# A change to a kernel

A Trainium2 kernel in raw Bass. Each change is traced through the code before it is run; then its result is given, and at the end why.

## The inputs

From the reference program:

~~~python
D_MODEL = 1024
BATCH = 1
SEQ = 256
DEPTH = 1
N_MEM = 256
GDN_HEADS = 4
GDN_DK = 128
GDN_DV = 128
GDN_CONV = 4
GDN_CHUNK = 64
DIFF_HEADS = 4
DIFF_DQK = 64
DIFF_DV = 2 * DIFF_DQK
Q_BLOCK = 128
XA_HEADS = 4
XA_DH = D_MODEL // XA_HEADS
N_EXPERTS = 32
TOP_K = 4
D_FF = D_MODEL
SWIGLU_ALPHA = 1.702
SWIGLU_LIMIT = 7.0
MOE_BLOCK = 128
LN_EPS = 1e-5
RMS_EPS = 1e-6
DEEPNORM_ALPHA = (2 * DEPTH) ** 0.25
DEEPNORM_BETA = (8 * DEPTH) ** -0.25
GDN_QK_W = GDN_HEADS * GDN_DK
GDN_V_W = GDN_HEADS * GDN_DV
DIFF_QK_W = DIFF_HEADS * 2 * DIFF_DQK
DIFF_V_W = DIFF_HEADS * DIFF_DV
MIX_WIDTH = GDN_V_W + DIFF_V_W
IN_SIZES = (GDN_QK_W, GDN_QK_W, GDN_V_W, GDN_V_W, GDN_HEADS, GDN_HEADS, DIFF_QK_W, DIFF_QK_W, DIFF_V_W)
IN_COLS = sum(IN_SIZES)
kernel_name = 'hybrid_gdn_diffattn_memxattn_moe_deepnorm'
~~~

The reference program's inputs, by name, type and shape:

~~~text
x: float32 [1, 256, 1024]
mem: float32 [1, 256, 1024]
w_in: float32 [1, 1024, 3592]
gdn_conv_w: float32 [1, 4, 1, 1536]
gdn_a_log: float32 [1, 4]
gdn_dt_bias: float32 [1, 4]
gdn_norm_w: float32 [1, 128]
diff_lq1: float32 [1, 64]
diff_lk1: float32 [1, 64]
diff_lq2: float32 [1, 64]
diff_lk2: float32 [1, 64]
diff_norm_w: float32 [1, 128]
w_out: float32 [1, 1024, 1024]
ln1_g: float32 [1, 1024]
ln1_b: float32 [1, 1024]
xa_wq: float32 [1, 1024, 1024]
xa_wk: float32 [1, 1024, 1024]
xa_wv: float32 [1, 1024, 1024]
xa_wo: float32 [1, 1024, 1024]
ln2_g: float32 [1, 1024]
ln2_b: float32 [1, 1024]
router_w: float32 [1, 1024, 32]
router_b: float32 [1, 32]
exp_w_gate: float32 [1, 32, 1024, 1024]
exp_b_gate: float32 [1, 32, 1024]
exp_w_up: float32 [1, 32, 1024, 1024]
exp_b_up: float32 [1, 32, 1024]
exp_w_down: float32 [1, 32, 1024, 1024]
exp_b_down: float32 [1, 32, 1024]
ln3_g: float32 [1, 1024]
ln3_b: float32 [1, 1024]
~~~

## The kernel

This version passes the check below. Parts that the changes do not touch are left out, as marked.

~~~python
from contextlib import ExitStack
import numpy as np
import concourse.bass as bass
from concourse import mybir
F32 = mybir.dt.float32
I32 = mybir.dt.int32
ALU = mybir.AluOpType
ACT = mybir.ActivationFunctionType
AX_X = mybir.AxisListType.X
P = 128
D_MODEL = 1024
SEQ = 256
TB = SEQ // P
KC = D_MODEL // P
HALF = D_MODEL // 2
DEPTH = 1
ALPHA = (2 * DEPTH) ** 0.25
LN_EPS = 1e-5
# ... lines 19 to 26 left out
FIRST_LEVEL = 5
# ... lines 28 to 31 left out
NEG = -3.0e38
N_EXPERTS = 32
TOP_K = 4
CAP = 32
# ... lines 36 to 40 left out
K_ID, K_IOTA, K_UT, K_US, K_ONE, K_CM, K_SOLVE = 0, 128, 192, 320, 448, 576, 960
N_CONST = K_SOLVE
S_EYE, S_BLOCK, S_LEVT = 0, 256, 260
N_SOLVE = S_LEVT + P * (LEVELS - FIRST_LEVEL)
K_END = K_SOLVE + N_SOLVE
def constants():
# ... lines 47 to 62 left out
    for level in range(FIRST_LEVEL, LEVELS):
        at = K_SOLVE + S_LEVT + P * (level - FIRST_LEVEL)
# ... lines 65 to 70 left out
def unit_table():
# ... lines 72 to 85 left out
    u += [("U0", "A"), ("U1", "A"), ("WT", "A"), ("sc2_0", "D"), ("sc2_1", "D"), ("S", "A"), ("O0", "A"), ("aT1", "A")]
    u += [("WS", "D"), ("sc3_0", "D"), ("sc3_1", "D"), ("km2", "A"), ("aT2", "A"), ("O1", "A")]
    u += [("km3", "A"), ("aT3", "A"), ("vm0", "A"), ("OD0", "A"), ("OD1", "A"), ("vm1", "A")]
# ... lines 89 to 104 stand in the diff
    return UNIT_AT[name] % 8
def before_in_bank(name):
    return LAST_USE[name] if name in LAST_USE else UNITS[UNIT_AT[name] - 8][0]
def emptied(name):
    at = UNIT_AT[name]
    engine = UNITS[at][1]
    return engine, sum(e == engine for _, e in UNITS[:at + 1])
ATTENTION_LOADS = [
    ("w_in", C_QK, 1024, 0), ("w_in", C_QK, 1024, 1), ("w_in", C_VZ, 1024, 0), ("w_in", C_VZ, 1024, 1),
# ... lines 114 to 126 stand in the diff
    ctx = ExitStack()
    with ctx:
        def sb(name, cols, dt=F32, rows=P):
            return ctx.enter_context(nc.sbuf_tensor(name, [rows, cols], dt))
        def sem(name):
            return ctx.enter_context(nc.semaphore(name))
# ... lines 133 to 147 left out
        (ring, conv_out, sz, memT_mem, mem_mem, km, vm, dqk, dv, lt_mem, kv_mem, xT_mem, ln_mem, m1_mem, at_mem, x_sb,
         tail_mem, conv_in) = (region[n] for n, _ in main_cols)
        odd_slot = {G0: start["conv_out"], U0: start["dqk"], G1: start["memT_mem"], U1: start["km"],
                    D0: start["kv_mem"], D1: start["ln_mem"]}
# ... lines 152 to 158 stand in the diff
        xT = xT_mem[:, :].rearrange("p (k t) -> p k t", k=KC)
        mem3 = mem_mem[:, :].rearrange("p (b n) -> p b n", b=TB)
        memT = memT_mem[:, :].rearrange("p (k t) -> p k t", k=KC)
# ... lines 162 to 164 left out
        def pairs(mem, at, n=PAIRS):
# ... lines 166 to 179 left out
        vm3 = vm[:, :].rearrange("p (b n) -> p b n", b=TB)
# ... lines 181 to 186 left out
        oT = conv_in[:, 0:2048].rearrange("p (k t) -> p k t", k=KC)
        ident = kst[:, K_ID:K_ID + P]
        upper = kst[:, K_UT:K_UT + P]
        strict = kst[:, K_US:K_US + P]
        ones = kst[:, K_ONE:K_ONE + P]
# ... lines 192 to 197 left out
        products = conv_out[:, 1024:1280]
        diag, diag_X, diag_XT = (conv_out[:, 256 * i:256 * (i + 1)].rearrange("p (g c) -> p g c", g=PAIRS) for i in (5, 6, 7))
        ln_g, ln_b = ln_mem[:, 0:D_MODEL], ln_mem[:, D_MODEL:2 * D_MODEL]
        ln3_at = ROLE_SLOT[G0] * SLOT_COLS
        ln3_g, ln3_b = ring[:, ln3_at:ln3_at + D_MODEL], ring[:, ln3_at + D_MODEL:ln3_at + 2 * D_MODEL]
        at = [0]
        def take(n):
            at[0] += n
            return small[:, at[0] - n:at[0]]
        columns = take(80)
        convw = columns[:, 0:48]
        gcol1, bcol1, gcol2, bcol2 = (columns[:, 48 + 8 * i:56 + 8 * i] for i in range(4))
# ... lines 210 to 223 left out
        mv = take(2)
        rstd = take(1)
        bn_fin = [bn, take(12)]
# ... lines 227 to 232 stand in the diff
        rb = take(32)
# ... lines 234 to 240 stand in the diff
            return v.unsqueeze(1).broadcast_to([P, n, k])
        columns_raw = sz[0:80, 0:128]
        lam_raw = vm[:, 0:256]
# ... lines 244 to 248 left out
        ba_pick = dqk[:, 512:520]
        xg_sb, gu_sb = conv_in[:, 0:256], conv_in[:, 512:1024]
        emask = conv_in[0:N_EXPERTS, 512:576]
# ... lines 252 to 257 stand in the diff
        gsel = conv_in[:, 2816:3072].rearrange("p (b c s) -> p b c s", b=TB, c=4)
        gsel_rows = conv_in[:, 2816:3072].rearrange("p (b s) -> p b s", b=TB)
        y_sb = tail_mem[:, 0:512]
        ebias = tail_mem[:, 512:1024].rearrange("p (w n) -> p w n", w=2)
        hT = kst[:, K_UT:K_UT + 256].rearrange("p (j f s) -> p j f s", j=4, f=2)
        selw = kst[:, K_CM + P:K_CM + P + TB * CAP].rearrange("p (b s) -> p b s", b=TB)
        alpha_eye = kst[:, K_CM:K_CM + P]
        bias_raw = m1_mem[0:2 * N_EXPERTS, :].rearrange("p (w c j) -> p w j c", w=2, j=4)
# ... lines 266 to 269 left out
        acc = [[bank(f"acc{2 * b + h}") for h in range(2)] for b in range(TB)]
# ... lines 271 to 273 left out
        unit_filled = sem("unit_filled")
        act_emptied = sem("act_emptied")
        dve_emptied = sem("dve_emptied")
        ring_full = [sem(f"ring_full{s}") for s in range(SLOTS)]
        odd_full = [sem(f"odd_full{role}") for role in range(6)]
        ring_used = sem("ring_used")
# ... lines 280 to 285 left out
        ld_ln = sem("ld_ln")
        y_zero = sem("y_zero")
        alpha_ready = sem("alpha_ready")
        ld_rt, ld_bias, ld_bdown = sem("ld_rt"), sem("ld_bias"), sem("ld_bdown")
        ld_cols = sem("ld_cols")
        gu0_used = sem("gu0_used")
# ... lines 292 to 302 left out
        var_in, var_out = sem("var_in"), sem("var_out")
# ... lines 304 to 310 left out
        sm_in, sm_exp = sem("sm_in"), sem("sm_exp")
        a_ready = sem("a_ready")
        mix_ready = sem("mix_ready")
# ... lines 314 to 319 stand in the diff
        sel_ready = sem("sel_ready")
        gsel_ready = sem("gsel_ready")
        xg_done, xg_copied = sem("xg_done"), sem("xg_copied")
        xgT_done, xgT_ready = sem("xgT_done"), sem("xgT_ready")
        gu_done, gu_copied = sem("gu_done"), sem("gu_copied")
        guT_done = sem("guT_done")
        gselT_done, gselT_ready = sem("gselT_done"), sem("gselT_ready")
# ... lines 327 to 330 left out
        ln_applied = sem("ln_applied")
# ... lines 332 to 334 left out
        def wait_emptied(eng, name):
            engine, count = emptied(name)
            eng.wait_ge(act_emptied if engine == "A" else dve_emptied, count)
        block = ctx.enter_context(nc.Block())
        @block.sync
        def _(sp):
# ... lines 341 to 345 left out
            def load_needed_later():
# ... lines 347 to 352 left out
                sp.dma_start(mem3, d["mem"][0].rearrange("(b p) n -> p b n", p=P)).then_inc(ld_mem, 16)
                sp.dma_start(rb, d["router_b"][0:1, :].partition_broadcast(P)).then_inc(ld_rt, 16)
            for i, (name, col, cols, half) in enumerate(ATTENTION_LOADS):
# ... lines 356 to 359 left out
                if i >= SLOTS:
                    sp.wait_ge(ring_used, i - SLOTS + 1)
# ... lines 362 to 366 left out
                sp.dma_start(dst, src).then_inc(ring_full[i % SLOTS], 16)
            def load_role(role, e, odd, ahead=0):
                w = d[ROLE_INPUT[role]][0, ahead:].rearrange("e (h p j) n -> e h p (j n)", h=2, j=4)
                h = (0, 0, 1, 1, 0, 1)[role]
                at = weights_at(role, odd)
                dst = main[:, at:at + SLOT_COLS]
# ... lines 373 to 394 stand in the diff
                return sp.value_load(itab[0:1, bass.ds(e + (T_CUM + ahead), 1)], min_val=1, max_val=MAX_BLOCKS)
            def load_expert(e, ahead, odd):
                done = blocks_through(e, ahead - 2)
                sp.wait_ge(gu0_used, done)
                load_role(G0, e, odd, ahead)
                load_role(U0, e, odd, ahead)
                sp.wait_ge(gu_done, done)
                load_role(G1, e, odd, ahead)
                load_role(U1, e, odd, ahead)
                sp.wait_ge(d0_used, done)
                load_role(D0, e, odd, ahead)
                sp.wait_ge(y_done, done)
# ... lines 407 to 410 left out
            sp.wait_ge(gu0_used, blocks_through(N_EXPERTS - 2))
            sp.dma_start(ln3_g, d["ln3_g"][0:1, :].partition_broadcast(P)).then_inc(ld_ln, 16)
            sp.dma_start(ln3_b, d["ln3_b"][0:1, :].partition_broadcast(P)).then_inc(ld_ln, 16)
# ... lines 414 to 419 left out
        def _(pool):
# ... lines 421 to 435 left out
            pool.wait_ge(unit_filled, UNIT_AT["ktok1"] + 1)
# ... lines 437 to 445 left out
            for level in range(FIRST_LEVEL, LEVELS):
                if level == FIRST_LEVEL:
                    wait_emptied(pool, "vtok1")
                else:
                    pool.wait_ge(unit_filled, UNIT_AT[f"M{level - 1}_1"] + 1)
                pool.tensor_tensor(BT, LT, tile_b(levT[level], PAIRS, P), ALU.mult).then_inc(bt_ready, 1)
            def root(i, v):
                pool.wait_ge(var_in, i + 1)
                pool.tensor_tensor(v, v, minus_half[:, 0:v.shape[1]], ALU.pow).then_inc(var_out, 1)
            for i in range(4):
# ... lines 456 to 469 stand in the diff
            root(9, rstd_fin[1])
            for h in range(2):
                cols = slice(h * HALF, (h + 1) * HALF)
                pool.wait_ge(fin_in, h + 1)
                pool.tensor_tensor(x3[:, 0, cols], x3[:, 0, cols], ln3_b[:, cols], ALU.add).then_inc(fin_out, 1)
        @block.scalar
        def _(act):
            act.dma_start(ident, d["consts"][:, K_ID:K_ID + P]).then_inc(ld_ident, 16)
            for h in range(2):
                act.dma_start(x3[:, 1, h * HALF:(h + 1) * HALF], d["x"][0, P:SEQ, h * HALF:(h + 1) * HALF]).then_inc(ld_x[2 + h], 16)
# ... lines 480 to 486 left out
            def load_gains(name):
                act.dma_start(ln_g, d[name + "_g"][0:1, :].partition_broadcast(P)).then_inc(ld_ln, 16)
                act.dma_start(ln_b, d[name + "_b"][0:1, :].partition_broadcast(P)).then_inc(ld_ln, 16)
            def filled(name):
                act.wait_ge(unit_filled, UNIT_AT[name] + 1)
                return bank(name)
            def empty(name, dst, src=None, func=ACT.Copy, **kw):
                ps = filled(name)
                act.activation(dst, ps[:, :] if src is None else src(ps), func, **kw).then_inc(act_emptied, 1)
            def as3(n):
                return lambda ps: ps[:, :].rearrange("p (g s) -> p g s", g=n)
# ... lines 498 to 525 left out
            for i in range(4):
                part = sq_mem[:, 512 * i:512 * (i + 1)]
# ... lines 528 to 552 left out
            def empty_T(name, i, dst, gains=None):
                ps = filled(f"{name}{i}")
                tok = slice((i // 2) * P, (i // 2 + 1) * P)
                if gains is None:
                    act.activation(dst[:, 4 * (i % 2):4 * (i % 2) + 4, tok], as3(4)(ps), ACT.Copy).then_inc(act_emptied, 1)
                    return
                for j in range(4):
                    k = 4 * (i % 2) + j
                    last = act.activation(dst[:, k, tok], ps[:, j * P:(j + 1) * P], ACT.Identity,
                                          scale=gains[0][:, k:k + 1], bias=gains[1][:, k:k + 1])
                last.then_inc(act_emptied, 1)
            def diff_exp(h, c):
                i = 2 * h + c
                act.wait_ge(sm_in, i + 1)
                for q, (a, b) in enumerate(((0, P), (P, 3 * P))):
                    act.activation(dp[h % 2][:, c, a:b], dp[h % 2][:, c, a:b], ACT.Exp, scale=DIFF_SCALE,
                                   bias=stat_nb[:, 4 * (h % 2) + 2 * c + q:4 * (h % 2) + 2 * c + q + 1],
# ... lines 570 to 620 left out
            def cross_exp(h):
                act.wait_ge(xsm_in, h + 1)
                for b in range(TB):
                    act.activation(xp[:, h, b, :], bank(f"xs{h}")[:, b * 256:(b + 1) * 256], ACT.Exp, scale=XA_SCALE,
                                   bias=stat_nb[:, 2 * h + b:2 * h + b + 1],
# ... lines 626 to 637 left out
            act.wait_ge(ln_ready, 2)
            load_gains("ln2")
            cross_exp(3)
            act.wait_ge(y_zero, 1)
            for h in range(2):
                act.dma_start(y_sb[64 * h:64 * h + N_EXPERTS, :], d["exp_b_down"][0][:, h * HALF:(h + 1) * HALF]).then_inc(ld_bdown, 16)
# ... lines 644 to 649 stand in the diff
            empty_pT(2)
            empty_oT(0)
            empty_oT(1)
# ... lines 653 to 665 stand in the diff
                act.activation(gu_sb, gu_bank[:, :], ACT.Copy).then_inc(gu_copied, 1)
                act.wait_ge(xg_done, n + 1)
                act.activation(xg_sb, xg_bank[:, 0:256], ACT.Copy).then_inc(xg_copied, 1)
                act.wait_ge(mg_ready, n + 1)
                act.activation(hT, mg, ACT.Sigmoid, scale=SWIGLU_ALPHA).then_inc(sig_ready, 1)
                act.wait_ge(gselT_done, n + 2)
                act.activation(gselT, gselT_bank[:, 0:256], ACT.Copy).then_inc(gselT_ready, 1)
                act.wait_ge(y_done, n + 1)
                act.activation(y_sb, y_bank[:, :], ACT.Copy).then_inc(y_copied, 1)
# ... lines 675 to 680 left out
            for h in range(2):
                act.activation(x3[:, 0, h * HALF:(h + 1) * HALF], acc[0][h][:, :], ACT.Identity, scale=rstd_fin[0],
                               bias=shift_fin).then_inc(standardised, 1)
# ... lines 684 to 688 left out
        def _(pe):
            def begin(name):
                u = UNIT_AT[name]
                if u >= 8:
                    wait_emptied(pe, before_in_bank(name))
                return bank(name)
            def need(*names):
                for name in names:
                    wait_emptied(pe, name)
            def arrived(i):
                pe.wait_ge(ring_full[i % SLOTS], 16 * (i // SLOTS + 1))
# ... lines 700 to 712 left out
            def token_major(name, srcT, b, w, col, parts=()):
                ps = begin(name)
                for k in range(KC):
                    if k in dict(parts):
                        need(dict(parts)[k])
                    last = pe.matmul(ps[:, :], srcT[:, k, b * P:(b + 1) * P], w(k)[:, col:col + 512],
                                     start=(k == 0), stop=(k == KC - 1))
                last.then_inc(unit_filled, 1)
            def through(*loads):
                return lambda k: slots[loads[k // 4] % SLOTS][:, k % 4, :]
            def used_up(n, after):
                pe.wait_ge(unit_filled, UNIT_AT[after] + 1)
                pe.sem_inc(ring_used, n)
# ... lines 726 to 908 left out
            def tokens_T(name, i, src):
                transpose_block(f"{name}{i}", src[:, i // 2, :], range(4 * (i % 2), 4 * (i % 2) + 4))
# ... lines 911 to 930 left out
            def cross_scores(h):
# ... lines 932 to 937 left out
                last.then_inc(unit_filled, 1)
# ... lines 939 to 945 left out
            pe.wait_ge(ln_applied, 2)
# ... lines 947 to 951 left out
            xq_part(0, 1).then_inc(unit_filled, 1)
            xq_part(1, 1).then_inc(unit_filled, 1)
            cross_scores(0)
            xq_part(2, 1).then_inc(unit_filled, 1)
# ... lines 956 to 963 stand in the diff
                for m in range(2):
                    for b in range(TB):
                        last = pe.transpose(ps[:, (2 * m + b) * P:(2 * m + b + 1) * P], xp[:, h, b, m * P:(m + 1) * P], ident)
                last.then_inc(unit_filled, 1)
            def cross_out(h):
# ... lines 969 to 972 left out
                for j in range(2):
                    for m in range(2):
                        c = 2 * h + j
                        last = pe.matmul(ps[:, j * SEQ:(j + 1) * SEQ], vm3[:, m, c * P:(c + 1) * P], pT[:, h, m, :],
                                         start=(m == 0), stop=(m == 1))
                last.then_inc(unit_filled, 1)
# ... lines 979 to 1040 stand in the diff
                    for h in range(2):
                        for u in range(2):
                            at = 64 * h + CAP * u
                            last = pe.matmul(ps[at:at + CAP, 0:256], selw[:, b, :], quarters[:, h, u, :, :],
                                             start=(b == 0), stop=(b == 1))
                return last
            def gathered_T(ps):
                for v in range(2):
# ... lines 1049 to 1055 stand in the diff
                pe.wait_ge(cnt_ready, 1)
                ps = begin("cum")
# ... lines 1058 to 1074 stand in the diff
                for h in range(2):
                    last = pe.matmul(acc[b][h][:, :], gselT[64 * h:64 * h + 64, b * P:(b + 1) * P],
                                     y_sb[64 * h:64 * h + 64, :], start=False, stop=final)
                    if final:
                        last.then_inc(scat_done, 1)
            def work(n, e, odd, first=False):
                def arrived(role):
                    if odd:
                        pe.wait_ge(odd_full[role], e * 8 + 8)
                    else:
                        pe.wait_ge(ring_full[ROLE_SLOT[role]], e * 8 + 16 * (ROLE_EARLIER[role] + 1))
                def weights(role, k, half):
                    at = weights_at(role, odd) + (k % 4) * D_MODEL + half * HALF
                    return main[:, at:at + HALF]
                def gate_up(k):
                    for side, role in ((0, (G0, G1)[k // 4]), (1, (U0, U1)[k // 4])):
                        for f in range(2):
                            at = 64 * side + CAP * f
                            last = pe.matmul(gu_bank[at:at + CAP, :], xg_chunk(k), weights(role, k, f),
                                             start=(k == 0), stop=(k == KC - 1))
                    return last
                arrived(G0)
# ... lines 1097 to 1112 stand in the diff
                pe.wait_ge(gselT_ready, n + 1)
                gather(xg_bank).then_inc(xg_done, 1)
                pe.wait_ge(y_copied, n + 1)
# ... lines 1116 to 1123 left out
                def down(f, role):
                    arrived(role)
                    for pair in range(2):
                        for h in range(2):
                            for odd_j in range(2):
                                at, j = 64 * h + CAP * odd_j, 2 * pair + odd_j
# ... lines 1130 to 1133 left out
                down(0, D0).then_inc(d0_used, 1)
                pe.wait_ge(gsel_ready, n + 1)
                for b in range(TB):
# ... lines 1137 to 1150 stand in the diff
                    work(n, e, odd=True)
            pe.wait_ge(y_copied, blocks + 1)
            pe.wait_ge(gselT_ready, blocks + 1)
# ... lines 1154 to 1156 left out
        def _(dve):
            tt, ts, stt = dve.tensor_tensor, dve.tensor_scalar, dve.scalar_tensor_tensor
            def filled(name):
                dve.wait_ge(unit_filled, UNIT_AT[name] + 1)
                return bank(name)
            def as3(ps, n):
                return ps[:, :].rearrange("p (g s) -> p g s", g=n)
            dve.wait_ge(ld_ident, 16)
            dve.reduce_sum(ba_pick, ident.rearrange("p (c n) -> p n c", c=4)[:, 0:8, :], AX_X).then_inc(ba_picked, 1)
            for i in (0, 2, 1, 3):
                dve.tensor_copy(xT[:, 4 * (i % 2):4 * (i % 2) + 4, (i // 2) * P:(i // 2 + 1) * P], as3(filled(f"xT{i}"), 4)).then_inc(dve_emptied, 1)
# ... lines 1168 to 1329 left out
            def mean_square(i):
                part = rs16[:, 4 * i:4 * i + 4]
# ... lines 1332 to 1365 left out
            bn3 = bn.rearrange("p (a s) -> p a s", a=2)
            def standardise(b):
                xb = x3[:, b, :]
                dve.drain()
                dve.bn_aggr(mv, bn3)
                dve.drain()
                ts(rstd, mv[:, 1:2], LN_EPS, None, ALU.add).then_inc(var_in, 1)
# ... lines 1373 to 1397 stand in the diff
                    k = 4 + j
                    last = ts(xT[:, k, P:2 * P], ps[:, j * P:(j + 1) * P], gains[0][:, k:k + 1], gains[1][:, k:k + 1],
                              ALU.mult, ALU.add)
# ... lines 1401 to 1407 stand in the diff
                dve.sem_inc(dve_emptied, 1)
                dve.reciprocal(stat_r[:, 2 * h:2 * h + 2], stat_l[:, 2 * h:2 * h + 2])
                dve.drain()
                tt(xp[:, h, :, :], xp[:, h, :, :], row_b(stat_r[:, 2 * h:2 * h + 2], 2, 256), ALU.mult).then_inc(xp_ready, 1)
            for h in range(HEADS):
# ... lines 1413 to 1416 left out
                dve.drain()
                ts(stat_nb[:, 2 * h:2 * h + 2], stat_mx[:, 2 * h:2 * h + 2], -XA_SCALE, None, ALU.mult).then_inc(xsm_in, 1)
# ... lines 1419 to 1445 stand in the diff
            dve.drain()
            dve.sem_inc(dve_emptied, 1)
# ... lines 1448 to 1457 left out
            for r in range(2, SEQ // CAP):
                dve.drain()
# ... lines 1460 to 1484 stand in the diff
            dve.drain()
            dve.sem_inc(dve_emptied, 1)
            ts(emask, iota[0:32, :], cumc[0:32, 1:2], None, ALU.is_ge).then_inc(cnt_ready, 1)
            ps = filled("etab")
            ts(erow, ps[0:1, 0:64], float(N_EXPERTS - 1), None, ALU.min).then_inc(dve_emptied, 1)
            dve.drain()
# ... lines 1491 to 1496 stand in the diff
            def block_vectors(n, e):
                e_next = dve.value_load(itab[0:1, bass.ds(n + (T_E + 1), 1)], min_val=0, max_val=N_EXPERTS - 1)
                dve.drain()
                dve.wait_ge(gselT_done, n + 1)
# ... lines 1501 to 1513 left out
                ts(mg, mg, SWIGLU_LIMIT, None, ALU.min).then_inc(mg_ready, 1)
# ... lines 1515 to 1538 left out
            def gained(h):
                x, g, _ = halves(0, h)
                dve.wait_ge(standardised, h + 1)
                tt(x, x, g, ALU.mult).then_inc(fin_in, 1)
            def centred(h):
                x, g, _ = halves(1, h)
# ... lines 1545 to 1560 left out
            for h in range(2):
                x, _, shift = halves(1, h)
# ... lines 1563 to 1585 left out
~~~

## The check

Each version is built for the chip and then run in the instruction-level simulator with its race detector on. The run must end, and the outputs must be finite and agree with the reference within bounds. A version can fail by a data race, a semaphore race, a deadlock, NaN or inf, wrong values, a read of memory that it has not written, or a refusal by the build. The simulator fills memory that was never written with NaN and refuses most reads of bytes that still belong to an earlier tile.

## Change 1, to the kernel above

~~~diff
--- before.py
+++ after.py
@@ -89,16 +89,16 @@
     u += [("mixT0", "A"), ("mixT1", "D"), ("mixT2", "A"), ("mixT3", "D")]
     u += [("h0", "D"), ("h1", "D"), ("h2", "D"), ("x1T0", "A"), ("x1T1", "A"), ("h3", "D"), ("x1T2", "A"), ("x1T3", "D")]
     u += [("xq0", "A"), ("xq1", "A"), ("xs0", "D"), ("xq2", "A"), ("xs1", "D"), ("xq3", "A"), ("xs2", "D")]
-    u += [("xs3", "D"), ("vm2", "A"), ("pT0", "A"), ("pT1", "A"), ("vm3", "A"), ("pT2", "A"), ("oT0", "A"), ("oT1", "A")]
-    u += [("pT3", "A"), ("oT2", "A"), ("oT3", "A")]
-    u += [("wo0", "D"), ("wo1", "D"), ("wo2", "D"), ("x2T0", "A"), ("x2T1", "A"), ("wo3", "D"), ("bT", "A")]
-    u += [("x2T2", "A"), ("x2T3", "D"), ("router", "D")] + [(f"acc{i}", "kept") for i in range(4)]
-    u += [("pos", "D"), ("xg0", "A"), ("xgT0", "D"), ("cum", "D"), ("GT", "A"), ("etab", "D")]
+    u += [("xs3", "D"), ("vm2", "A"), ("bT", "A"), ("pT0", "A"), ("pT1", "A"), ("vm3", "A"), ("pT2", "A"), ("oT0", "A")]
+    u += [("oT1", "A"), ("pT3", "A"), ("oT2", "A"), ("oT3", "A"), ("rw", "D")]
+    u += [("wo0", "D"), ("wo2", "D"), ("x2T0", "A"), ("wo1", "D"), ("x2T2", "A"), ("x2T1", "A"), ("wo3", "D")]
+    u += [("rt0", "D"), ("x2T3", "A"), ("rt1", "D"), ("acc0", "kept"), ("pos", "D"), ("acc1", "kept"), ("xg0", "A")]
+    u += [("acc2", "kept"), ("acc3", "kept"), ("xgT0", "A"), ("cum", "D"), ("etab", "D"), ("GT", "A")]
     return u
 UNITS = unit_table()
 UNIT_AT = {name: i for i, (name, _) in enumerate(UNITS)}
 N_UNITS = len(UNITS)
-LAST_USE = {"xgT0": "pos", "cum": "router", "GT": "x2T3", "etab": "GT"}
+LAST_USE = {"xgT0": "pos", "cum": "rt1", "etab": "x2T3", "GT": "etab"}
 def bank_at(name):
     while name in LAST_USE:
         name = LAST_USE[name]
@@ -114,13 +114,15 @@
     ("w_in", C_DQK, 1024, 0), ("w_in", C_DQK, 1024, 1), ("w_in", C_DV, 512, None),
     ("xa_wk", 0, 1024, 0), ("xa_wk", 0, 1024, 1), ("w_out", 0, 1024, 0), ("w_out", 0, 1024, 1),
     ("xa_wv", 0, 1024, 0), ("xa_wv", 0, 1024, 1), ("xa_wq", 0, 1024, 0), ("xa_wq", 0, 1024, 1),
-    ("xa_wo", 0, 1024, 0), ("xa_wo", 0, 1024, 1),
+    ("xa_wo", 0, 512, None), ("xa_wo", 512, 512, None),
 ]
 N_ATT = len(ATTENTION_LOADS)
 SLOTS = 6
 G0, U0, G1, U1, D0, D1 = range(6)
 ROLE_INPUT = ["exp_w_gate", "exp_w_up", "exp_w_gate", "exp_w_up", "exp_w_down", "exp_w_down"]
-ROLE_SLOT = [(N_ATT + r) % SLOTS for r in range(SLOTS)]
+ROLE_FOLLOWS = [13, 14, 11, 12, 15, 16]
+ROLE_RELEASES = [13, 13, 15, 15, 16, 17]
+ROLE_SLOT = [i % SLOTS for i in ROLE_FOLLOWS]
 SLOT_COLS = 4 * D_MODEL
 ROLE_EARLIER = [sum(i % SLOTS == s for i in range(N_ATT)) for s in ROLE_SLOT]
 def trunk_kernel(nc, d, out):
@@ -152,7 +154,7 @@
         def weights_at(role, odd):
             return odd_slot[role] if odd else ROLE_SLOT[role] * SLOT_COLS
         kst = sb("kst", N_CONST)
-        small = sb("small", 696)
+        small = sb("small", 700)
         itab = sb("itab", TABLE + 32, I32)
         slots = [ring[:, s * 4096:(s + 1) * 4096].rearrange("p (k n) -> p k n", k=4) for s in range(SLOTS)]
         x3 = x_sb[:, :].rearrange("p (b n) -> p b n", b=TB)
@@ -227,6 +229,7 @@
         mv_fin = [mv, take(2)]
         rstd_fin = [rstd, take(1)]
         shift_fin = take(1)
+        centre = take(1)
         top8 = take(16)
         gsum = take(2)
         nblk, cumc = take(2), take(2)
@@ -234,7 +237,7 @@
         eps_rms = take(1)
         minus_half = take(4)
         logit, expl, M, G, pos = (take(64) for _ in range(5))
-        assert at[0] <= 696
+        assert at[0] <= 700
         def row_b(v, n, k):
             return v.unsqueeze(2).broadcast_to([P, n, k])
         def tile_b(v, n, k):
@@ -252,6 +255,10 @@
         erow = conv_in[0:1, 576:640]
         mg, mu = (conv_in[:, 256 * i:256 * (i + 1)].rearrange("p (j f s) -> p j f s", j=4, f=2) for i in (4, 5))
         router_w = conv_in[:, 2048:2048 + KC * N_EXPERTS]
+        router_w3 = router_w.rearrange("p (k e) -> p k e", k=KC)
+        biased_w3 = at_mem[:, 0:KC * N_EXPERTS].rearrange("p (k e) -> p k e", k=KC)
+        router_sums = at_mem[:, 256:256 + 2 * N_EXPERTS]
+        x2T = [mem.rearrange("p (k t) -> p k t", k=KC) for mem in (at_mem, m1_mem)]
         xgT = conv_in[:, 2304:2560].rearrange("p (v h u s) -> p v h u s", v=2, h=2, u=2)
         gselT = conv_in[:, 2560:2816]
         gpad = conv_in[:, 2816:3072].rearrange("p (b c e) -> p b c e", b=TB, c=2)
@@ -314,6 +321,9 @@
         ln_ready = sem("ln_ready")
         xsm_in, xsm_exp, xp_ready = sem("xsm_in"), sem("xsm_exp"), sem("xp_ready")
         rt_in, rt_exp = sem("rt_in"), sem("rt_exp")
+        rsum_ready, chosen = sem("rsum_ready"), sem("chosen")
+        cent_in, centred_x = sem("cent_in"), sem("centred_x")
+        x2T3_first = sem("x2T3_first")
         route_ready = sem("route_ready")
         cnt_ready = sem("cnt_ready")
         tab_ready = sem("tab_ready")
@@ -373,22 +383,23 @@
                 src = w[bass.ds(e, 1), h, :, :].rearrange("e p n -> p (e n)")
                 sp.dma_start(dst, src).then_inc(odd_full[role] if odd else ring_full[ROLE_SLOT[role]], 16)
             def load_first(role):
-                sp.wait_ge(ring_used, N_ATT + role - SLOTS + 1)
+                sp.wait_ge(ring_used, ROLE_RELEASES[role])
                 load_role(role, 0, odd=False)
             sp.wait_ge(mix_ready, 4)
             load_role(G0, 1, odd=True)
+            load_first(G0)
+            load_first(U0)
             sp.wait_ge(unit_filled, UNIT_AT["xs3"] + 1)
             load_role(U0, 1, odd=True)
-            for role in (G0, U0, G1, U1):
-                load_first(role)
+            load_first(G1)
+            load_first(U1)
             sp.wait_ge(unit_filled, UNIT_AT["oT3"] + 1)
             load_role(G1, 1, odd=True)
             load_role(U1, 1, odd=True)
+            load_role(D0, 1, odd=True)
             load_first(D0)
             load_first(D1)
-            sp.wait_ge(unit_filled, UNIT_AT["router"] + 1)
-            load_role(D0, 1, odd=True)
-            sp.wait_ge(ln_ready, 4)
+            sp.wait_ge(ln_ready, 5)
             load_role(D1, 1, odd=True)
             sp.wait_ge(tab_ready, 1)
             def blocks_through(e, ahead=0):
@@ -456,14 +467,21 @@
                 root(i, rs16[:, 4 * i:4 * i + 4])
             pool.memset(y_sb, 0.0).then_inc(y_zero, 1)
             pool.memset(gpad, 0.0).then_inc(y_zero, 1)
-            for i, name in enumerate(("x1T3", "x2T3")):
-                root(4 + 2 * i, rstd)
-                root(5 + 2 * i, rstd)
-                pool.wait_ge(unit_filled, UNIT_AT[name] + 1)
-                pool.wait_ge(ld_ln, 32 * (i + 1))
-                pool.tensor_tensor(x3[:, 1, :], x3[:, 1, :], ln_g, ALU.mult)
-                pool.drain()
-                pool.tensor_tensor(x3[:, 1, :], x3[:, 1, :], ln_b, ALU.add).then_inc(ln_ready, 1)
+            root(4, rstd)
+            root(5, rstd)
+            pool.wait_ge(unit_filled, UNIT_AT["x1T3"] + 1)
+            pool.wait_ge(ld_ln, 32)
+            pool.tensor_tensor(x3[:, 1, :], x3[:, 1, :], ln_g, ALU.mult)
+            pool.drain()
+            pool.tensor_tensor(x3[:, 1, :], x3[:, 1, :], ln_b, ALU.add).then_inc(ln_ready, 1)
+            root(6, rstd_fin[0])
+            root(7, rstd_fin[1])
+            pool.wait_ge(ld_ln, 64)
+            pool.wait_ge(centred_x, 1)
+            pool.drain()
+            pool.scalar_tensor_tensor(x3[:, 1, 0:HALF], x3[:, 1, 0:HALF], rstd_fin[1], ln_g[:, 0:HALF], ALU.mult, ALU.mult)
+            pool.drain()
+            pool.tensor_tensor(x3[:, 1, 0:HALF], x3[:, 1, 0:HALF], ln_b[:, 0:HALF], ALU.add).then_inc(ln_ready, 1)
             pool.sem_inc(y_copied, 1)
             pool.sem_inc(gselT_ready, 1)
             root(8, rstd_fin[0])
@@ -644,6 +662,7 @@
             act.dma_start(router_w.rearrange("p (k e) -> p k e", k=KC),
                           d["router_w"][0].rearrange("(k p) e -> p k e", p=P)).then_inc(ld_rt, 16)
             empty_vm(2)
+            empty("bT", ebias, as3(2))
             empty_pT(0)
             empty_pT(1)
             empty_vm(3)
@@ -653,13 +672,19 @@
             empty_pT(3)
             empty_oT(2)
             empty_oT(3)
-            for i in range(3):
-                if i == 2:
-                    empty("bT", ebias, as3(2))
-                empty_T("x2T", i, xT, (gcol2, bcol2))
+            for i in (0, 2, 1):
+                empty(f"x2T{i}", x2T[i // 2][:, 4 * (i % 2):4 * (i % 2) + 4, :], as3(4))
+            ps = filled("x2T3")
+            act.activation(x2T[1][:, 4:6, :], ps[:, 0:256].rearrange("p (k t) -> p k t", k=2), ACT.Copy).then_inc(x2T3_first, 1)
+            act.activation(x2T[1][:, 6:8, :], ps[:, 256:512].rearrange("p (k t) -> p k t", k=2), ACT.Copy).then_inc(act_emptied, 1)
+            act.wait_ge(cent_in, 1)
+            for h in range(2):
+                part = x3[:, 1, h * HALF:(h + 1) * HALF]
+                act.activation(part, part, ACT.Identity, bias=centre).then_inc(centred_x, 1)
             act.wait_ge(rt_in, 1)
             act.activation(expl, expl, ACT.Exp).then_inc(rt_exp, 1)
             empty("xg0", xg_sb, lambda ps: ps[:, 0:256])
+            empty("xgT0", xgT, lambda ps: ps[:, 0:256].rearrange("p (v h u s) -> p v h u s", v=2, h=2, u=2))
             empty("GT", gselT, lambda ps: ps[:, 0:256])
             def block_copies(n):
                 act.wait_ge(gu_done, n + 1)
@@ -956,8 +981,15 @@
             cross_scores(1)
             channel_major("xq3", through(13, 14), (6, 7), xT)
             cross_scores(2)
+            used_up(2, "xq3")
             cross_scores(3)
             vm_unit(2)
+            pe.wait_ge(ld_bias, 32)
+            ps = begin("bT")
+            for w in range(2):
+                for j in range(4):
+                    last = pe.transpose(ps[:, (4 * w + j) * 64:(4 * w + j + 1) * 64], bias_raw[:, w, j, :], ident[0:64, 0:64])
+            last.then_inc(unit_filled, 1)
             def probs_T(h):
                 pe.wait_ge(xp_ready, h + 1)
                 ps = begin(f"pT{h}")
@@ -979,62 +1011,71 @@
             probs_T(0)
             probs_T(1)
             vm_unit(3)
-            used_up(4, "vm3")
+            used_up(2, "vm3")
             probs_T(2)
             cross_out(0)
             cross_out(1)
             probs_T(3)
             cross_out(2)
             cross_out(3)
-            arrived(15)
-            arrived(16)
-            for i in range(4):
-                if i == 3:
-                    pe.wait_ge(ln_applied, 3)
-                    tokens_T("x2T", 0, x3)
-                    tokens_T("x2T", 1, x3)
-                token_major(f"wo{i}", oT, i // 2, through(15, 16), (i % 2) * HALF, ((0, "oT2"), (6, "oT3")))
-            pe.wait_ge(ld_bias, 32)
-            ps = begin("bT")
-            for w in range(2):
-                for j in range(4):
-                    last = pe.transpose(ps[:, (4 * w + j) * 64:(4 * w + j + 1) * 64], bias_raw[:, w, j, :], ident[0:64, 0:64])
-            last.then_inc(unit_filled, 1)
-            pe.wait_ge(ld_rt, 32)
-            router_ps = begin("router")
-            def route_block(b, parts=()):
-                for k in range(KC):
-                    if k in dict(parts):
-                        need(dict(parts)[k])
-                    last = pe.matmul(router_ps[:, 32 * b:32 * b + 32], xT[:, k, b * P:(b + 1) * P], router_w[:, 32 * k:32 * k + 32],
+            pe.wait_ge(rsum_ready, 1)
+            pe.matmul(begin("rw")[:, 0:2 * N_EXPERTS], ones, router_sums, start=True, stop=True).then_inc(unit_filled, 1)
+            wo_w = [slots[i % SLOTS].rearrange("p k n -> p (k n)").rearrange("p (k n) -> p k n", k=KC) for i in (15, 16)]
+            def wo_steps(ps, i, steps):
+                for k in steps:
+                    last = pe.matmul(ps[:, :], oT[:, k, (i // 2) * P:(i // 2 + 1) * P], wo_w[i % 2][:, k, :],
                                      start=(k == 0), stop=(k == KC - 1))
                 return last
-            warm_bank = begin("acc0")
-            def keep_warm(products):
-                for _ in range(products):
-                    pe.matmul(warm_bank[:, 0:P], ident, ident, start=True, stop=True)
-            need("x2T1")
-            route_block(0)
-            keep_warm(6)
-            used_up(2, "wo3")
-            pe.wait_ge(ln_applied, 4)
+            arrived(15)
+            ps = begin("wo0")
+            need("oT2")
+            wo_steps(ps, 0, range(0, 6))
+            need("oT3")
+            wo_steps(ps, 0, range(6, 8)).then_inc(unit_filled, 1)
+            wo_steps(begin("wo2"), 2, range(0, 8)).then_inc(unit_filled, 1)
+            need("wo0")
+            tokens_T("x2T", 0, x3)
+            used_up(1, "wo2")
+            arrived(16)
+            wo_steps(begin("wo1"), 1, range(0, 8)).then_inc(unit_filled, 1)
+            need("wo2")
             tokens_T("x2T", 2, x3)
+            bank_wo3 = begin("wo3")
+            wo_steps(bank_wo3, 3, range(0, 4))
+            need("wo1")
+            tokens_T("x2T", 1, x3)
+            wo_steps(bank_wo3, 3, range(4, 8)).then_inc(unit_filled, 1)
+            def route(ps, b, steps):
+                for k in steps:
+                    last = pe.matmul(ps[:, 0:N_EXPERTS], x2T[b][:, k, :], router_w3[:, k, :], start=(k == 0), stop=(k == KC - 1))
+                return last
+            def begin_sum(i):
+                pe.matmul(begin(f"acc{i}")[:, :], alpha_eye, x3[:, i // 2, (i % 2) * HALF:(i % 2 + 1) * HALF],
+                          start=True, stop=False).then_inc(unit_filled, 1)
+            need("rw", "x2T1")
+            route(begin("rt0"), 0, range(0, 8)).then_inc(unit_filled, 1)
+            used_up(1, "wo3")
+            need("wo3")
             tokens_T("x2T", 3, x3)
-            keep_warm(6)
-            route_block(1, ((0, "x2T2"), (4, "x2T3"))).then_inc(unit_filled, 1)
+            ps = begin("rt1")
+            need("x2T2")
+            route(ps, 1, range(0, 4))
+            pe.wait_ge(x2T3_first, 1)
+            route(ps, 1, range(4, 6))
+            need("x2T3")
+            route(ps, 1, range(6, 8)).then_inc(unit_filled, 1)
             pe.wait_ge(alpha_ready, 1)
-            for i in range(4):
-                ps = warm_bank if i == 0 else begin(f"acc{i}")
-                pe.wait_ge(ln_ready, 3 if i < 2 else 4)
-                pe.matmul(ps[:, :], alpha_eye, x3[:, i // 2, (i % 2) * HALF:(i % 2 + 1) * HALF],
-                          start=True, stop=False).then_inc(unit_filled, 1)
-            pe.wait_ge(route_ready, 1)
+            pe.wait_ge(ln_ready, 3)
+            begin_sum(0)
+            pe.wait_ge(chosen, 1)
             ps = begin("pos")
             pe.matmul(ps[:, 0:32], strict, M[:, 0:32], start=True, stop=True)
-            pe.matmul(ps[:, 32:64], strict, M[:, 32:64], start=True, stop=False)
-            pe.matmul(ps[:, 32:64], ones, M[:, 0:32], start=False, stop=True)
+            pe.matmul(ps[:, 32:64], ones, M[:, 0:32], start=True, stop=False)
+            pe.wait_ge(chosen, 2)
+            pe.matmul(ps[:, 32:64], strict, M[:, 32:64], start=False, stop=True)
             pe.matmul(ps[0:32, 64:65], M[:, 0:32], ones[:, 0:1], start=True, stop=False)
             pe.matmul(ps[0:32, 64:65], M[:, 32:64], ones[:, 0:1], start=False, stop=True).then_inc(unit_filled, 1)
+            begin_sum(1)
             def gather(ps):
                 for b in range(TB):
                     quarters = x3[:, b, :].rearrange("p (h c u v) -> p h u c v", h=2, u=2, v=2)
@@ -1049,7 +1090,10 @@
                     last = pe.transpose(ps[:, v * P:(v + 1) * P], xg_sb.rearrange("p (c v) -> p v c", v=2)[:, v, :], ident)
                 return last
             pe.wait_ge(sel_ready, 1)
+            pe.wait_ge(ln_ready, 5)
             gather(begin("xg0")).then_inc(unit_filled, 1)
+            begin_sum(2)
+            begin_sum(3)
             need("xg0")
             gathered_T(begin("xgT0")).then_inc(unit_filled, 1)
             def block_counts():
@@ -1058,17 +1102,16 @@
                 pe.matmul(ps[0:32, 0:1], upper[0:32, 0:32], nblk[0:32, 0:1], start=True, stop=True)
                 pe.matmul(ps[0:1, 32:64], nblk[0:32, 0:1], upper[0:32, 0:32], start=True, stop=True).then_inc(unit_filled, 1)
             def gates_T():
-                pe.wait_ge(route_ready, 2)
+                pe.wait_ge(route_ready, 1)
                 ps = begin("GT")
+                pe.sem_inc(gselT_done, 1)
                 for b in range(TB):
                     last = pe.transpose(ps[:, b * P:(b + 1) * P], gpad[:, b, :, :].rearrange("p c e -> p (c e)"), ident)
                 last.then_inc(unit_filled, 1)
             def block_table():
                 pe.wait_ge(cnt_ready, 2)
                 ps = begin("etab")
-                pe.sem_inc(gselT_done, 1)
                 pe.matmul(ps[0:1, 0:64], ones[0:32, 0:1], emask, start=True, stop=True).then_inc(unit_filled, 1)
-            tables = {0: block_counts, 1: gates_T, 3: block_table}
             def xg_chunk(k):
                 return xgT[:, k % 2, k // 4, k % 4 // 2, :]
             def scatter(b, final=False):
@@ -1097,16 +1140,18 @@
                 arrived(U0)
                 for k in range(4):
                     last = gate_up(k)
-                    if k == 3:
-                        last.then_inc(gu0_used, 1)
-                    if first and k in tables:
-                        tables[k]()
+                    if first and k == 0:
+                        block_counts()
+                last.then_inc(gu0_used, 1)
+                if first:
+                    block_table()
                 arrived(G1)
                 arrived(U1)
                 for k in range(4, KC):
                     last = gate_up(k)
                 last.then_inc(gu_done, 1)
                 if first:
+                    gates_T()
                     need("cum", "etab", "GT")
                     pe.wait_ge(ld_bdown, 32)
                 pe.wait_ge(sel_ready, n + 2)
@@ -1137,14 +1182,14 @@
                     last = pe.transpose(gselT_bank[:, b * P:(b + 1) * P], gsel_rows[:, b, :], ident)
                 last.then_inc(gselT_done, 1)
                 down(1, D1).then_inc(y_done, 1)
-            pe.wait_ge(xgT_ready, 1)
+            need("xgT0")
             work(0, 0, odd=False, first=True)
             pe.wait_ge(tab_ready, 1)
             blocks = pe.value_load(itab[0:1, T_CUM + N_EXPERTS - 1:T_CUM + N_EXPERTS], min_val=N_EXPERTS, max_val=MAX_BLOCKS)
             with pe.Fori(1, blocks) as n:
                 e = pe.value_load(itab[0:1, bass.ds(n + T_E, 1)], min_val=0, max_val=N_EXPERTS - 1)
                 parity = pe.to_reg(e % 2)
-                pe.wait_ge(xgT_ready, n + 1)
+                pe.wait_ge(xgT_ready, n)
                 with pe.If_eq(parity, 0):
                     work(n, e, odd=False)
                 with pe.If_ne(parity, 0):
@@ -1373,25 +1418,11 @@
                 roots[0] += 1
                 dve.wait_ge(var_out, roots[0])
                 return ts(xb, xb, mv[:, 0:1], rstd, ALU.subtract, ALU.mult)
-            def residual(name, b, h):
+            def residual(name, b, h, stats=bn3):
                 part = x3[:, b, h * HALF:(h + 1) * HALF]
                 stt(part, part, ALPHA, filled(name)[:, :], ALU.mult, ALU.add).then_inc(dve_emptied, 1)
                 dve.drain()
-                dve.bn_stats(bn3[:, h, :], part)
-            def gains(b, loads, g=ln_g, bias=ln_b):
-                dve.wait_ge(ld_ln, loads)
-                dve.drain()
-                tt(x3[:, b, :], x3[:, b, :], g, ALU.mult)
-                dve.drain()
-                return tt(x3[:, b, :], x3[:, b, :], bias, ALU.add)
-            def norm_both(unit, transposed, loads):
-                for b in range(TB):
-                    residual(f"{unit}{2 * b}", b, 0)
-                    residual(f"{unit}{2 * b + 1}", b, 1)
-                    standardise(b).then_inc(ln_applied, 1)
-                    if b == 0:
-                        dve.wait_ge(unit_filled, UNIT_AT[transposed + "1"] + 1)
-                        gains(0, loads).then_inc(ln_ready, 1)
+                dve.bn_stats(stats[:, h, :], part)
             def empty_T(name, gains):
                 ps = filled(name)
                 for j in range(4):
@@ -1401,7 +1432,17 @@
                 last.then_inc(dve_emptied, 1)
             for b in range(TB):
                 dve.tensor_copy(xT[:, 4:8, b * P:(b + 1) * P], as3(filled(f"mixT{2 * b + 1}"), 4)).then_inc(dve_emptied, 1)
-            norm_both("h", "x1T", 32)
+            for b in range(TB):
+                residual(f"h{2 * b}", b, 0)
+                residual(f"h{2 * b + 1}", b, 1)
+                standardise(b).then_inc(ln_applied, 1)
+                if b == 0:
+                    dve.wait_ge(unit_filled, UNIT_AT["x1T1"] + 1)
+                    dve.wait_ge(ld_ln, 32)
+                    dve.drain()
+                    tt(x3[:, 0, :], x3[:, 0, :], ln_g, ALU.mult)
+                    dve.drain()
+                    tt(x3[:, 0, :], x3[:, 0, :], ln_b, ALU.add).then_inc(ln_ready, 1)
             empty_T("x1T3", (gcol1, bcol1))
             def cross_probs(h):
                 dve.wait_ge(xsm_exp, 2 * h + 2)
@@ -1419,27 +1460,63 @@
             cross_probs(HEADS - 1)
             dve.wait_ge(ln_ready, 2)
             ts(alpha_eye, ident, ALPHA, None, ALU.mult).then_inc(alpha_ready, 1)
-            norm_both("wo", "x2T", 64)
-            empty_T("x2T3", (gcol2, bcol2))
-            ps = filled("router")
+            dve.wait_ge(ld_rt, 32)
+            tt(biased_w3, router_w3, row_b(bcol2, KC, N_EXPERTS), ALU.mult)
+            dve.drain()
+            tt(router_w3, router_w3, row_b(gcol2, KC, N_EXPERTS), ALU.mult)
+            dve.drain()
+            dve.reduce_sum(router_sums[:, 0:N_EXPERTS], router_w3.rearrange("p k e -> p e k"), AX_X)
+            dve.reduce_sum(router_sums[:, N_EXPERTS:2 * N_EXPERTS], biased_w3.rearrange("p k e -> p e k"), AX_X)
+            dve.drain()
+            dve.sem_inc(rsum_ready, 1)
+            ps = filled("rw")
+            stt(router_w3, ps[:, 0:N_EXPERTS].unsqueeze(1).broadcast_to([P, KC, N_EXPERTS]), -1.0 / D_MODEL, router_w3, ALU.mult, ALU.add)
+            tt(rb, rb, ps[:, N_EXPERTS:2 * N_EXPERTS], ALU.add)
+            dve.drain()
+            dve.sem_inc(dve_emptied, 1)
+            bn_pair = [v.rearrange("p (a s) -> p a s", a=2) for v in bn_fin]
             l3, e3, M3, G3 = (v.rearrange("p (b n) -> p b n", b=2) for v in (logit, expl, M, G))
-            tt(l3, ps[:, 0:64].rearrange("p (b n) -> p b n", b=2), rb.unsqueeze(1).broadcast_to([P, 2, 32]), ALU.add)\
-                .then_inc(dve_emptied, 1)
-            dve.drain()
-            for b in range(TB):
-                dve.max(top8[:, 8 * b:8 * b + 8], l3[:, b, :])
-            dve.drain()
-            t8 = top8.rearrange("p (b n) -> p b n", b=2)
-            dve.memset(t8[:, :, TOP_K:8], NEG)
-            dve.drain()
-            for b in range(TB):
-                dve.match_replace(M3[:, b, :], t8[:, b, :], l3[:, b, :], NEG)
-            dve.drain()
-            ts(M, M, NEG, None, ALU.is_equal).then_inc(route_ready, 1)
+            def spread_of(b):
+                dve.drain()
+                dve.bn_aggr(mv_fin[b], bn_pair[b])
+                dve.drain()
+                ts(rstd_fin[b], mv_fin[b][:, 1:2], LN_EPS, None, ALU.add).then_inc(var_in, 1)
+            def choose(b):
+                top = top8[:, 8 * b:8 * b + 8]
+                stt(l3[:, b, :], filled(f"rt{b}")[:, 0:N_EXPERTS], rstd_fin[b], rb, ALU.mult, ALU.add).then_inc(dve_emptied, 1)
+                dve.drain()
+                dve.max(top, l3[:, b, :])
+                dve.drain()
+                dve.memset(top[:, TOP_K:8], NEG)
+                dve.drain()
+                dve.match_replace(M3[:, b, :], top, l3[:, b, :], NEG)
+                dve.drain()
+                ts(M3[:, b, :], M3[:, b, :], NEG, None, ALU.is_equal).then_inc(chosen, 1)
+            residual("wo0", 0, 0, bn_pair[0])
+            residual("wo2", 1, 0, bn_pair[1])
+            residual("wo1", 0, 1, bn_pair[0])
+            spread_of(0)
+            dve.wait_ge(ld_ln, 64)
+            dve.wait_ge(var_out, 7)
+            dve.wait_ge(unit_filled, UNIT_AT["x2T1"] + 1)
+            stt(x3[:, 0, :], x3[:, 0, :], mv_fin[0][:, 0:1], ln_g, ALU.subtract, ALU.mult)
+            dve.drain()
+            stt(x3[:, 0, :], x3[:, 0, :], rstd_fin[0], ln_b, ALU.mult, ALU.add).then_inc(ln_ready, 1)
+            residual("wo3", 1, 1, bn_pair[1])
+            spread_of(1)
+            ts(centre, mv_fin[1][:, 0:1], -1.0, None, ALU.mult).then_inc(cent_in, 1)
+            choose(0)
+            dve.wait_ge(var_out, 8)
+            choose(1)
             for b in range(TB):
                 ts(e3[:, b, :], l3[:, b, :], top8[:, 8 * b:8 * b + 1], None, ALU.subtract)
             dve.drain()
             dve.sem_inc(rt_in, 1)
+            upper_half = slice(HALF, D_MODEL)
+            dve.wait_ge(centred_x, 2)
+            stt(x3[:, 1, upper_half], x3[:, 1, upper_half], rstd_fin[1], ln_g[:, upper_half], ALU.mult, ALU.mult)
+            dve.drain()
+            tt(x3[:, 1, upper_half], x3[:, 1, upper_half], ln_b[:, upper_half], ALU.add).then_inc(ln_ready, 1)
             ps = filled("pos")
             dve.tensor_copy(pos, ps[:, 0:64])
             dve.tensor_copy(cumc[0:32, 0:1], ps[0:32, 64:65])
@@ -1460,25 +1537,6 @@
                 stt(nblk[0:32, 0:1], cumc[0:32, 0:1], float(r * CAP), nblk[0:32, 0:1], ALU.is_gt, ALU.add)
             dve.drain()
             dve.sem_inc(cnt_ready, 1)
-            dve.wait_ge(rt_exp, 1)
-            dve.drain()
-            tt(G, expl, M, ALU.mult)
-            dve.drain()
-            dve.tensor_reduce(gsum, G3, AX_X, ALU.add)
-            dve.drain()
-            dve.reciprocal(gsum, gsum)
-            dve.drain()
-            dve.wait_ge(y_zero, 2)
-            tt(gpad[:, :, :, 0:N_EXPERTS], G3.unsqueeze(2).broadcast_to([P, TB, 2, N_EXPERTS]),
-               gsum.unsqueeze(2).unsqueeze(3).broadcast_to([P, TB, 2, N_EXPERTS]), ALU.mult).then_inc(route_ready, 1)
-            dve.drain()
-            tt(G3, G3, gsum.unsqueeze(2).broadcast_to([P, 2, 32]), ALU.mult)
-            dve.drain()
-            def copy_gathered(ps):
-                return dve.tensor_copy(xgT, ps[:, 0:256].rearrange("p (v h u s) -> p v h u s", v=2, h=2, u=2))
-            copy_gathered(filled("xgT0")).then_inc(dve_emptied, 1)
-            dve.drain()
-            dve.sem_inc(xgT_ready, 1)
             ps = filled("cum")
             dve.tensor_copy(cumc[0:32, 1:2], ps[0:32, 0:1])
             dve.tensor_copy(itab[0:1, T_CUM:T_CUM + 32], ps[0:1, 32:64])
@@ -1491,6 +1549,21 @@
             dve.tensor_copy(itab[0:1, T_E:T_E + 64], erow)
             dve.drain()
             dve.sem_inc(tab_ready, 1)
+            dve.wait_ge(rt_exp, 1)
+            tt(G, expl, M, ALU.mult)
+            dve.drain()
+            dve.tensor_reduce(gsum, G3, AX_X, ALU.add)
+            dve.drain()
+            dve.reciprocal(gsum, gsum)
+            dve.drain()
+            dve.wait_ge(y_zero, 2)
+            tt(gpad[:, :, :, 0:N_EXPERTS], G3.unsqueeze(2).broadcast_to([P, TB, 2, N_EXPERTS]),
+               gsum.unsqueeze(2).unsqueeze(3).broadcast_to([P, TB, 2, N_EXPERTS]), ALU.mult).then_inc(route_ready, 1)
+            dve.drain()
+            tt(G3, G3, gsum.unsqueeze(2).broadcast_to([P, 2, 32]), ALU.mult)
+            dve.drain()
+            def copy_gathered(ps):
+                return dve.tensor_copy(xgT, ps[:, 0:256].rearrange("p (v h u s) -> p v h u s", v=2, h=2, u=2))
             def copy_xgT():
                 copy_gathered(xgT_bank).then_inc(xgT_ready, 1)
             blocks = dve.value_load(itab[0:1, T_CUM + N_EXPERTS - 1:T_CUM + N_EXPERTS], min_val=N_EXPERTS, max_val=MAX_BLOCKS)
~~~

### Trace

1. Hunks in order.
 - Unit table: bT moves up, `rw`, `rt0`, `rt1` are new, the acc units are interleaved, and `LAST_USE` becomes cum→rt1, etab→x2T3, GT→etab.
 - Loads: xa_wo is split by columns, with new `ROLE_FOLLOWS` and `ROLE_RELEASES`.
 - Memory: `small` grows by 4 columns, with `centre`, `router_w3`, `biased_w3`, `router_sums` and `x2T` in at_mem and m1_mem.
 - Semaphores: rsum_ready, chosen, cent_in, centred_x, x2T3_first.
 - sync: expert loads come earlier. gpsimd: roots 6 and 7, half of the ln2 gains. scalar: x2T copies, centring, xgT0.
 - tensor: wo order, router on raw x, tables moved, `gselT_done` increment moved. vector: folded router, `choose`, gates after the table.

2. Units from xs3 = 0: vm2 1, bT 2, pT0 3, pT1 4, vm3 5, pT2 6, oT0 7, oT1 8, pT3 9, oT2 10, oT3 11, rw 12, wo0 13, wo2 14, x2T0 15, wo1 16, x2T2 17, x2T1 18, wo3 19, rt0 20, x2T3 21, rt1 22, acc0 23, pos 24, acc1 25, xg0 26, acc2 27, acc3 28, xgT0 29, cum 30, etab 31, GT 32. The tensor increments come in exactly this order. `wo3` begins before x2T1 but increments after it, as the table says.

3. Relative banks: acc are 7, 1, 3, 4; pos and xgT0 are 0; xg0 is 2; etab and GT are 5; cum is 6. The sums that stay open share no bank with the rest. No `before_in_bank` names a "kept" unit: acc0 waits for x2T0, acc1 for x2T2, acc2 for wo3, acc3 for rt0.

4. Do the emptying counts follow the order? Scalar: vm2, bT, pT0, pT1, vm3, pT2, oT0, oT1, pT3, oT2, oT3, x2T0, x2T2, x2T1, x2T3, xg0, xgT0, GT, which is its code. Vector: xs3, rw, wo0, wo2, wo1, wo3, rt0, rt1, pos, cum, etab, also its code. Counts agree.

5. Ring. Of 17 loads, `ROLE_FOLLOWS` gives slots 1, 2, 5, 0, 3, 4. Slots 0 to 4 had three loads and slot 5 two, so `ROLE_EARLIER` stays right. The releases: 11, then `used_up(2, "xq3")` gives 13, vm3 gives 15, wo2 gives 16, wo3 gives 17. G0 and U0 wait 13, G1 and U1 15, D0 16, D1 17. wo0 and wo2 read only slot 3 and wo1 and wo3 only slot 4, so each release matches. The last attention load waits 11, so no cycle arises.

6. Odd D1 starts at ln_mem and can cover m1_mem and at_mem. `sp.wait_ge(ln_ready, 5)` needs the vector's last add, which follows `filled("rt1")` in `choose(1)`; x2T is read out by then. Odd D0 covers kv_mem and perhaps xT. xT was last read by xq3, and the load waits for oT3. The other aliases are in lines left out.

7. Can `ln_ready` 3 be met by another increment? One of the two remaining ones comes from gpsimd after root 7, whose input is sent in `spread_of(1)`, after `residual("wo3", ...)` and its drain, hence after the third. Value 3 is unique; 5 needs both remaining ones.

8. Router algebra. logit = rstd·(x·gW − mean·S) + bW. `-1.0 / D_MODEL` times S added to each row of gW gives −mean·S after the product, and `rb` takes the bias sum. `ones` broadcasts the sum over partitions. rsum_ready follows a drain. x2T0 overwrites router_sums only after rw is filled. Values hold.

9. x3 accesses. x2T0, x2T2, x2T1 and x2T3 follow `need` of wo0, wo2, wo1 and wo3. The vector's normalising of block 0 waits for x2T1 filled. The scalar centring of block 1 waits for x2T3 filled and `cent_in`, sent after both statistics. centred_x 1 and 2 order gpsimd and vector on their halves. acc2, acc3 and the gather follow ln_ready 5.

10. `var_out`: waits 7 and 8 match roots 6 and 7. The later use of `roots[0]`, if any, is in lines left out. `xgT_ready` loses its first increment, and `pe.wait_ge(xgT_ready, n)` with `need("xgT0")` matches that.

11. emask and erow lie inside gu_sb. The scalar copy into gu_sb comes after `empty("GT", ...)`. GT waits for `route_ready`, which the vector sends after the table copy, so this overwrite is ordered.

12. `gselT_done`. `gpad` is `conv_in[:, 2816:3072]`, and `gsel` and `gsel_rows` are the same bytes. In `block_vectors(n, e)` the vector does `dve.wait_ge(gselT_done, n + 1)`. For n = 1 the value 2 comes from `last.then_inc(gselT_done, 1)` on the transposes that read `gsel_rows` in block 0, so the wait protects gsel against rewriting. For n = 0 it must protect gpad until the GT transposes have read it.

13. Before the change: `gates_T()` ran first; `block_table()` did `begin("etab")`, which waited for GT emptied, and only then `pe.sem_inc(gselT_done, 1)`. The increment implied that gpad had been read.

14. After: `pe.wait_ge(route_ready, 1)`, `ps = begin("GT")`, `pe.sem_inc(gselT_done, 1)`, and then the two `pe.transpose(..., gpad[...])`. `begin("GT")` waits for etab emptied, which says nothing of gpad reads. At value 1 neither transpose has been issued.

15. Is the vector close to that wait? It writes gpad, increments `route_ready`, drains, scales G3, reads the block count and enters its loop of blocks. It can pass `gselT_done >= 1` while the tensor engine is starting the transposes. Engines are ordered only by semaphores, and the Trainium skill's overview calls unsynchronised access to one memory a real hazard.

16. Could another wait close it? `gu_done` is incremented before `gates_T()`, so it does not cover GT. A wait on `guT_done` would, as those transposes presumably follow `need("cum", "etab", "GT")`. The gsel write itself stands in lines left out, 1501 to 1513 or 1515 to 1538. The printed wait opens the body and is the WAR guard for gsel, so the write likely follows it before the mg work. That exact place remains the open point.

17. Weighing: table order, ring, x3 and router algebra hold. The one defect found is that `gselT_done` reaches 1 before gpad is read, leaving the vector's first gsel write unordered against the GT transposes over conv_in columns 2816 to 3071. The race detector would be expected to report it as a data race. The values could also be hurt, but the race would be met first. A pass would need the hidden gsel write to sit behind a later wait.

Verdict before the run: it fails with a data race (chance of passing: 27 in 100).

### Result

The version was refused by the build.

~~~text
ValueError: I-273: Engine Pool is invalid for TensorScalarPtr instruction. Must be DVE. A scalar_tensor_tensor runs only on the Vector engine (DVE), and the compiler refuses the program. Use nc.vector.scalar_tensor_tensor
  line 1656, in kernel: trunk_kernel(nc, args, out)
  line 430, in trunk_kernel: @block.gpsimd
  line 482, in _: pool.scalar_tensor_tensor(x3[:, 1, 0:HALF], x3[:, 1, 0:HALF], rstd_fin[1], ln_g[:, 0:HALF], ALU.mult, ALU.mult)
~~~

## Trying a fix

The message says the build accepts `scalar_tensor_tensor` only on the Vector engine. The new gpsimd line that multiplies `x3[:, 1, 0:HALF]` by `rstd_fin[1]` and `ln_g[:, 0:HALF]` issues it on Pool, and no other printed Pool line does. The repair must keep this half on Pool, beside the vector's upper half, so the fused form becomes two `tensor_tensor` multiplies with a drain between them; `row_b` spreads the root along the row. Moving it to `dve` would give up that split. Behind the refusal stands the fault of steps 12 to 14: `gselT_done` reaches 1 before the GT transposes read `gpad`. Its increment has to follow `need("cum", "etab", "GT")`, where GT's emptying proves both transposes done, as before the change.

~~~diff
--- before.py
+++ after.py
@@ -480,5 +480,7 @@
             pool.wait_ge(centred_x, 1)
             pool.drain()
-            pool.scalar_tensor_tensor(x3[:, 1, 0:HALF], x3[:, 1, 0:HALF], rstd_fin[1], ln_g[:, 0:HALF], ALU.mult, ALU.mult)
+            pool.tensor_tensor(x3[:, 1, 0:HALF], x3[:, 1, 0:HALF], ln_g[:, 0:HALF], ALU.mult)
+            pool.drain()
+            pool.tensor_tensor(x3[:, 1:2, 0:HALF], x3[:, 1:2, 0:HALF], row_b(rstd_fin[1], 1, HALF), ALU.mult)
             pool.drain()
             pool.tensor_tensor(x3[:, 1, 0:HALF], x3[:, 1, 0:HALF], ln_b[:, 0:HALF], ALU.add).then_inc(ln_ready, 1)
@@ -1105,5 +1107,4 @@
                 pe.wait_ge(route_ready, 1)
                 ps = begin("GT")
-                pe.sem_inc(gselT_done, 1)
                 for b in range(TB):
                     last = pe.transpose(ps[:, b * P:(b + 1) * P], gpad[:, b, :, :].rearrange("p c e -> p (c e)"), ident)
@@ -1154,4 +1155,5 @@
                     gates_T()
                     need("cum", "etab", "GT")
+                    pe.sem_inc(gselT_done, 1)
                     pe.wait_ge(ld_bdown, 32)
                 pe.wait_ge(sel_ready, n + 2)
~~~

Pool keeps only `tensor_tensor`, a form the kernel already uses there with a broadcast input, and drains order the in-place steps. The later `gselT_done` increment keeps the count; scalar empties GT without waiting for the vector's block work, so no cycle arises. The refusal hid every run-time fault: a hidden alias under the earlier expert loads or `biased_w3` in `at_mem`, or a hidden use of `roots[0]`, could still fail. The traced parts hold, so a pass is more likely than not. Chance of passing: 70 in 100.

The patched version passed the check.

The run confirms that the build accepts the two Pool multiplies and that values agree; the patched version was not run on a chip. The patch cures the refusal and keeps the split. It costs Pool one more instruction and drain. The moved increment was not tested alone: that `gpad` was at risk rests on a `gsel` write in left-out lines. "Pool keeps only `tensor_tensor`" is false: `pool.memset(gpad, 0.0)` stays.

## Why change 1 failed

The deciding rule comes from the message: the build checks each instruction kind against its engine, before any wait or value counts. Before the change the vector engine applied the root in `standardise`, and Pool applied only the gain and the bias, each with `pool.tensor_tensor`.

For the second point the rule is that a count which frees a buffer must be reached only after its last read. `pe.sem_inc(gselT_done, 1)` has its partner on the vector engine, `dve.wait_ge(gselT_done, n + 1)`, and the old place of the increment, behind `begin("etab")`, supplied that order.

On a chip. The build refuses this version, so no program exists and nothing reaches a chip.

The trace in hindsight. Step 9 is true as far as it goes, but it leaves a check out. It says "centred_x 1 and 2 order gpsimd and vector on their halves", which checks order only and takes for granted that Pool can run the instruction. No step tested engine legality, though step 1 noted "half of the ln2 gains" on gpsimd. The printed code gave a cue: the Pool arithmetic shown elsewhere is `tensor_tensor`, while `scalar_tensor_tensor` is bound to `dve` as `stt`. That cue calls for a check; the refusal itself rests on the builder's rule.

Steps 12 to 16 named a second weakness. No run tests it alone: the build stopped the failing version, and the patched version already has the increment behind `need("cum", "etab", "GT")`. The early increment is plain in the printed lines; the race is likely, not shown, because the `gsel` write is left out. The verdict after step 17, that the version fails with a data race, is false, as a build refusal precedes any simulated access.

To carry over. When a change puts a new instruction kind on gpsimd, check first that the builder allows it on Pool: `scalar_tensor_tensor` is refused there, while the `tensor_tensor` forms of this kernel are accepted. Do this before tracing semaphores, because a build refusal comes before any race.
